# Mixer layer with attention, convolution, memory branch and two-level routed experts

A Trainium2 kernel in Tile, and a series of changes to it. Each change is traced through the code, then its result is given.

The first phase normalises 512 tokens, transposes them into `hh` and `hl`, and runs convolution, attention and memory branches whose projections are split float32r products that accumulate in PSUM. The output product then runs in eight blocks of 128 columns: while block `c` accumulates, `logits` and `back` handle block `c - 1`, adding router sums into the PSUM tile `lg` and storing the block's columns to `out` and `h2d`. The router picks two of 32 experts per token and builds token lists with one-hot matmuls; the expert loop then gathers rows on `G`, multiplies them by the weights of expert pairs, and adds the results into `out` by scatter. Weight chunks arrive ahead of use in the order of `seq` through `fetch`, which cycles over the 45 entries of `SLOTS`, many of them slots that earlier phases used. A tile gets its slot at its first write, after the slot's former tile is released, and the waits between conflicting accesses follow from the order of accesses in the code.

## The inputs

The reference program's inputs, by name, type and shape:

~~~text
x: float32 [1, 512, 1024]
mem: float32 [1, 256, 1024]
g_mix: float32 [1, 1024]
w_in: float32 [1, 1024, 5960]
b_gate: float32 [1, 3072]
g_qa: float32 [1, 64]
g_ka: float32 [1, 64]
g_idx_k: float32 [1, 64]
conv_w: float32 [1, 31, 1, 512]
conv_b: float32 [1, 512]
ln_g: float32 [1, 512]
ln_b: float32 [1, 512]
g_mem: float32 [1, 1024]
w_mem_kv: float32 [1, 1024, 1024]
g_qm: float32 [1, 128]
g_km: float32 [1, 128]
w_br_a: float32 [1, 512, 1024]
w_br_b: float32 [1, 512, 1024]
w_br_m: float32 [1, 512, 1024]
w_o: float32 [1, 1024, 1024]
g_ffn: float32 [1, 1024]
w_rg: float32 [1, 1024, 4]
b_rg: float32 [1, 4]
w_re: float32 [1, 1024, 32]
b_re: float32 [1, 32]
w_up: float32 [1, 32, 1024, 512]
w_down: float32 [1, 32, 256, 1024]
~~~

## The kernel

This version passes the check below. Parts that the changes do not touch are left out, as marked.

~~~python
from contextlib import ExitStack
import numpy as np
import concourse.bass as bass
import concourse.tile as tile
from concourse import mybir
F32 = mybir.dt.float32
F32R = mybir.dt.float32r
F16 = mybir.dt.float16
BF16 = mybir.dt.bfloat16
I32 = mybir.dt.int32
U32 = mybir.dt.uint32
AF = mybir.ActivationFunctionType
ALU = mybir.AluOpType
AX = mybir.AxisListType
PSUM = bass.MemoryType.PSUM
DRAM = bass.MemoryType.DRAM
P = 128
D = 1024
S = 512
NT = S // P
KD = D // P
NH = 8
HD = 64
CC = 512
CW = 31
NM = 256
MH = 4
NG = 4
EPG = 8
NE = 32
FF = 256
NW = NE // 2
CAP = 64
EPS = 1e-6
BIG = 1.0e30
GONE = -3.0e38
NPRE = 4
JX = 9
def pair(j):
    e = (j // EPG) * 2 * EPG + j % EPG
    return e, e + EPG
TURN = list(range(NPRE, NW)) + list(range(NPRE))
TURN.insert(TURN.index(JX) + 2, NW)
EARLY = [e for j in TURN[:NPRE] for e in pair(j)]
ENGS = (mybir.EngineType.Pool, mybir.EngineType.Activation, mybir.EngineType.PE,
        mybir.EngineType.DVE, mybir.EngineType.SP)
C_OFF = {}
# ... lines 48 to 52 left out
C_KEEP = C_OFF["ident"][0]
C_COLS = _n
S_OFF = {}
# ... lines 56 to 61 left out
S_COLS = _n
W_KEYS = ([(n, c) for c in range(4) for n in ("cg", "ca", "qm")] + [(n, k) for n in ("kv", "wo") for k in range(KD)]
          + [("pj", b, c) for b in range(3) for c in range(4)] + [("gt", b, c) for b in range(3) for c in range(8)]
          + [("rkv", i) for i in range(3)] + [(n, i) for n in ("rqi", "rqa") for i in range(4)])
RING = 3
SPLIT = 3
NFREE = 3
POOLED = 23
SLOTS = (["wn"] * NFREE + ["w3"] * 6 + ["w1"] * 6 + ["wx"] * 3 + ["ot"] * 4 + ["mg"] * 4
         + ["w"] * RING + ["wh", "wl", "xc", "wh", "wl", "wh", "wl"]
         + ["hw"] * 3 + ["hx"] * 2 + ["xc", "wg", "s5", "s5"])
AHEAD = 10
CONV_LOW = 1500
TOPK_LOW = 900
def build(nc, tc, I, O, dbg=None):
    V, A, G, T, SY = nc.vector, nc.scalar, nc.gpsimd, nc.tensor, nc.sync
    es = ExitStack()
    with es:
        cpool = es.enter_context(tc.tile_pool(name="cpool", bufs=1))
        wpool = es.enter_context(tc.tile_pool(name="wpool", bufs=RING))
        spool = es.enter_context(tc.tile_pool(name="spool", bufs=SPLIT))
        mpool = es.enter_context(tc.tile_pool(name="mpool", bufs=1))
        dpool = es.enter_context(tc.tile_pool(name="dpool", bufs=1, space=DRAM))
        h2d = dpool.tile([S, D], F32, name="h2d")
        def mark(label):
            if dbg and hasattr(dbg, "mark"):
                dbg.mark(label)
        xt0 = [mpool.tile([P, D], F32, name=f"x{t}", tag="mg", bufs=4) for t in range(NT)]
        p1a, p1b, pps = ExitStack(), ExitStack(), ExitStack()
        hp = es.enter_context(tc.tile_pool(name="hp", bufs=1, side="right"))
        bp = p1b.enter_context(tc.tile_pool(name="bp", bufs=1, side="right"))
        gp = p1a.enter_context(tc.tile_pool(name="gp", bufs=1))
        cst = cpool.tile([P, C_KEEP], F32, name="cst")
        csg = gp.tile([P, C_COLS - C_KEEP], F32, name="csg")
        sm = gp.tile([P, S_COLS], F32, name="sm")
        A.dma_start(sm[:, 0:2 * KD], I["sm"][:, 0:2 * KD])
        C = {k: cst[:, a:b] if b <= C_KEEP else csg[:, a - C_KEEP:b - C_KEEP] for k, (a, b) in C_OFF.items()}
        Q = {k: sm[:, a:b] for k, (a, b) in S_OFF.items()}
        ident = C["ident"]
        identr = cpool.tile([P, P], F32R, name="identr")
        tri16 = cpool.tile([P, 2 * P], BF16, name="tri16")
        nhalf = cpool.tile([P, 16], F32, name="nhalf")
        G.memset(nhalf, -0.5)
        def small(name, n, dt=F32, tag="small", bufs=16):
            return cpool.tile([P, n], dt, name=name, tag=tag, bufs=bufs)
        def split_into(wh, wl, w):
            A.copy(wh, w)
            V.tensor_sub(wl, w, wh.bitcast(F32))
        def raw_w(*key):
            w = wpool.tile([P, 1024], F32, name="w", tag="w")
            SY.dma_start(w, I["wp"][W_KEYS.index(key)])
            return w
        def split_w(w, n=1024):
            wh = spool.tile([P, 1024], F32R, name="wh", tag="wh")
            wl = spool.tile([P, 1024], F32R, name="wl", tag="wl")
            split_into(wh[:, :n], wl[:, :n], w[:, :n])
            return wh, wl
        def next_w(*key, n=1024):
            return split_w(raw_w(*key), n)
        def rsqrt(out, src, mul, add):
            V.tensor_scalar(out, src, mul, add, op0=ALU.mult, op1=ALU.add)
            G.tensor_tensor(out, out, nhalf[:, :out.shape[1]], op=ALU.pow)
        def evac_split(hi, lo, ps, scale=None):
            if scale is None:
                A.copy(hi, ps)
                V.tensor_sub(lo, ps, hi.bitcast(F32))
            else:
                A.activation(hi, ps, AF.Copy, scale=scale)
                V.scalar_tensor_tensor(lo, ps, scale, hi.bitcast(F32), op0=ALU.mult, op1=ALU.subtract)
        def mm3(ps, ah, al, bh, bl, first, last):
            T.matmul(ps, ah, bh, start=first, stop=False)
            T.matmul(ps, ah, bl, start=False, stop=False)
            T.matmul(ps, al, bh, start=False, stop=last)
        pp = pps.enter_context(tc.tile_pool(name="pp", bufs=1, space=PSUM))
        def mmt(name="mm"):
            return pp.tile([P, 512], F32, name=name, tag="mm", bufs=3)
        def pvt(name="pv"):
            return pp.tile([P, 512], F32, name=name, tag="pv", bufs=1)
        def sct(name="sc"):
            return pp.tile([P, 512], F32, name=name, tag="sc", bufs=2)
        def trt(dt=F32):
            return pp.tile([P, 512], dt, name="tr", tag="tr", bufs=2)
        BUFS = dict(A=8, B=8, gt=8, y=4, pt=5, ph=2, pl=2, ms=4)
        def g2(tag, name, dt=F32, shape=(P, 512)):
            pool = bp if tag in ("A", "B") else gp
            return pool.tile(list(shape), dt, name=name, tag=tag, bufs=BUFS[tag])
        def h_pairs(name):
            hi, lo = [], []
            for k in range(KD):
                if k >= 3:
                    x2 = hp.tile([P, 1024], F32R, name=f"{name}{k}", tag="hw" if k < 6 else "hx", bufs=3 if k < 6 else 2)
# ... lines 153 to 156 left out
                hi.append(hp.tile([P, 512], F32R, name=f"{name}h{k}", tag=tags[0], bufs=2 if k < 2 else 1))
                lo.append(hp.tile([P, 512], F32R, name=f"{name}l{k}", tag=tags[1], bufs=2 if k < 2 else 1))
            return hi, lo
        def ot_pair(name):
            return [[hp.tile([P, 2, S], F32R, name=f"{name}{v}{i}", tag="ot", bufs=4) for i in range(2)] for v in "hl"]
        conv_w = gp.tile([P, 4 * CW], F32, name="conv_wh")
        bgate = cpool.tile([P, 24], F32, name="bgate")
        lng = gp.tile([P, 8], F32, name="lng")
        gqk = gp.tile([P, 1], F32, name="gqk")
        b_r = cpool.tile([P, 36], F32, name="b_r")
        gwr = cpool.tile([P, KD * 36], F32, name="gwr")
        def rope_tables(g, name):
            t = gp.tile([P, NT, 4, 32], F32, name=name)
            cos = C["cos"].rearrange("p (t d) -> p t d", t=NT)
            sin = C["sin"].rearrange("p (t d) -> p t d", t=NT)
            g1 = g[:, None, 0:32].to_broadcast([P, NT, 32])
            g2_ = g[:, None, 32:64].to_broadcast([P, NT, 32])
            V.tensor_mul(t[:, :, 0, :], cos, g1)
            V.tensor_mul(t[:, :, 1, :], sin, g2_)
            V.tensor_mul(t[:, :, 2, :], cos, g2_)
            V.tensor_mul(t[:, :, 3, :], sin, g1)
            return t
        def sum_sq(ss, xt, on_act, tag="ms"):
            junk = g2(tag, "junk", BF16, (P, D))
            if on_act:
                A.activation(junk, xt, AF.Square, accum_out=ss)
            else:
                V.tensor_tensor_reduce(junk, xt, xt, scale=1.0, scalar=0.0, op0=ALU.mult, op1=ALU.add, accum_out=ss)
        mark("mem kv")
        kv_raw = [raw_w("kv", 0)]
        mx = [hp.tile([P, D], F32, name=f"m{i}", tag=("hx", "hw")[i // 2], bufs=2 + i // 2) for i in range(4)]
        SY.dma_start(mx[0], I["memt"][0])
        kv_raw.append(raw_w("kv", 1))
        SY.dma_start(mx[1], I["memt"][1])
        SY.dma_start(csg[:, 0:P], I["cst"][:, C_KEEP:C_KEEP + P])
        kv_raw.append(raw_w("kv", 2))
        mh = [g2("A", f"mh{k}", F32R) for k in range(4)]
        ml = [g2("A", f"ml{k}", F32R) for k in range(4)]
        for k in range(KD):
            o = (k % 2) * 256
            evac_split(mh[k // 2][:, o:o + 256], ml[k // 2][:, o:o + 256],
                       mx[k // 4][:, (k % 4) * 256:(k % 4 + 1) * 256], Q["g_mem"][:, k:k + 1])
        hh, hl = h_pairs("h")
        def transpose_x():
            for k in range(KD):
                ps = (trt if k % 2 == 0 else sct)()
                for t in range(NT):
                    T.transpose(ps[:, t * P:(t + 1) * P], xn[2 * t + k // 4][:, (k % 4) * P:(k % 4 + 1) * P], ident)
                evac_split(hh[k], hl[k], ps, Q["g_mix"][:, k:k + 1])
        kvp = [[mmt("kv00"), mmt("kv01")], [mmt("kv10"), pvt("kv11")]]
        xn, rm = [], []
        for k in range(KD):
            if k < NT:
                SY.dma_start(xt0[k], I["x"][k])
            elif k < NT + 2:
                SY.dma_start(mx[k - 2], I["mem"][k - NT])
            if k == 3:
                for t in range(NT):
                    ss = small("ss", 1)
                    sum_sq(ss, xt0[t], t != 1, "y")
                    rsqrt(ss, ss, 1.0 / D, EPS)
                    for i in range(2):
                        xn.append(g2("B", f"xn{t}{i}"))
                        V.tensor_scalar_mul(xn[-1], xt0[t][:, i * 512:(i + 1) * 512], ss)
            if k == 5:
                transpose_x()
            wh, wl = split_w(kv_raw[k] if k < RING else raw_w("kv", k))
            for m in range(2):
                o = (k % 2) * 256 + m * P
                ah, al = mh[k // 2][:, o:o + P], ml[k // 2][:, o:o + P]
                for n in range(2):
                    mm3(kvp[m][n], ah, al, wh[:, n * 512:(n + 1) * 512], wl[:, n * 512:(n + 1) * 512],
                        k == 0, k == KD - 1)
        SY.dma_start(sm[:, 2 * KD:], I["sm"][:, 2 * KD:])
        V.tensor_mul(gqk, Q["g_qm"], Q["g_km"])
        for m in range(2):
            rm.append(small("rm", 1, tag="rm", bufs=2))
            sum_sq(rm[m], mx[2 + m], True)
            rsqrt(rm[m], rm[m], 1.0 / D, EPS)
        vmh, vml, kn = [], [], []
# ... lines 237 to 260 left out
        def cm_unit(ps, wh, wl, rh=None, rl=None, parts=1):
            rh, rl = rh or hh, rl or hl
            n = len(rh)
            for i in range(parts):
                for a, b in ((wh, rh), (wl, rh), (wh, rl)):
                    for k in range(i * n // parts, (i + 1) * n // parts):
                        T.matmul(ps, a[:, k * P:(k + 1) * P], b[k], start=(a is wh and b is rh and k == 0),
                                 stop=(b is rl and k == n - 1))
        mark("conv")
        U = [gp.tile([P, CW - 1 + S], F32, name=f"u{c}", tag="u", bufs=4) for c in range(4)]
        Y = [None] * 4
        def conv_tap(c, j):
            w = conv_w[:, c * CW + j:c * CW + j + 1]
            if j == 0:
                Y[c] = g2("y", f"y{c}")
                V.tensor_scalar(Y[c], U[c][:, 0:S], w, Q["conv_b"][:, c:c + 1], op0=ALU.mult, op1=ALU.add)
            else:
                V.scalar_tensor_tensor(Y[c], U[c][:, j:j + S], w, Y[c], op0=ALU.mult, op1=ALU.add)
# ... lines 279 to 305 left out
        QM, PM = {}, {}
# ... lines 307 to 358 left out
        def gate_unit(b, c):
            ps = mmt("gate")
            cm_unit(ps, *next_w("gt", b, c))
            t = g2("gt", "gt")
            A.activation(t, ps, AF.Tanh, scale=0.5, bias=bgate[:, b * 8 + c:b * 8 + c + 1])
            return t
        MG = [None] * 4
        def merged(c):
            if MG[c // 2] is None:
                MG[c // 2] = mpool.tile([P, 1024], F32, name=f"mg{c // 2}", tag="mg", bufs=4)
            return MG[c // 2][:, (c % 2) * 512:(c % 2 + 1) * 512]
# ... lines 370 to 403 left out
        for i in range(NFREE):
            w = cpool.tile([P, 1024], F32, name="we", tag="wn", bufs=NFREE)
# ... lines 406 to 446 left out
        wix = gp.tile([P, 32], F32, name="wix")
# ... lines 448 to 500 left out
        QI = {}
# ... lines 502 to 507 left out
        def idx_scores(t):
            n = (t + 1) * P
            sc = gp.tile([P, CW - 1 + S], F32, name=f"score{t}", tag="u", bufs=4)[:, 0:n]
# ... lines 511 to 526 left out
        def topk(t):
            with tc.high_priority(offset=-TOPK_LOW):
                for r in range(16):
                    v8 = small(f"v8{t}", 8, tag="v8", bufs=4)
                    V.max(v8, sel[t])
                    V.match_replace(sel[t], v8, sel[t], GONE)
                V.tensor_scalar(sel[t], sel[t], GONE * 0.5, -BIG, op0=ALU.is_gt, op1=ALU.mult)
# ... lines 534 to 539 left out
        rsa = gp.tile([P, 32], F32, name="rsa")
        raws = tm_group(512, 2, range(NT), "rqa")
        QA = {}
# ... lines 543 to 584 left out
        PA = {}
# ... lines 586 to 652 left out
        ea = es.enter_context(tc.tile_pool(name="ea", bufs=1, reuse_waits="tile"))
        rp = es.enter_context(tc.tile_pool(name="rp", bufs=1, side="right", reuse_waits="tile"))
        at_pos = {}
        def expert_at(e):
            return nc.values_load(ordi[0:1, e:e + 1], engines=(mybir.EngineType.SP,), min_val=0, max_val=NE - 1,
                                  skip_runtime_bounds_check_because="an index of 32 values")
        def chunk(e, c):
            if e in EARLY:
                return I["we"][e, c]
            if e not in at_pos:
                at_pos[e] = expert_at(e)
            return I["we"][bass.ds(at_pos[e], 1), c].rearrange("o p n -> (o p) n")
        seq = []
        for j, last in zip(TURN + [None], [None] + TURN):
            if j is not None and j != NW:
                seq += [(e, c) for c in range(3) for e in pair(j)]
            if last is not None and last != NW:
                seq += [(e, 4 + f) for f in range(2) for e in pair(last)]
            if j is not None and j != NW:
                seq += [(e, 3) for e in pair(j)]
        pools = dict(wn=cpool, ot=hp, hw=hp, hx=hp, w3=rp, xc=rp, w1=ea, wx=ea, w=wpool, wh=spool, wl=spool, s5=ea, wg=ea, mg=mpool)
        slots = SLOTS
        bufs = {tag: slots.count(tag) for tag in slots}
        fetched, used = list(first_we), [0]
        def fetch(count, behind=None):
            for n in range(len(fetched), min(len(fetched) + count, len(seq))):
                tag = slots[n % len(slots)]
                w = pools[tag].tile([P, 1024], F32, name="we", tag=tag, bufs=bufs[tag])
                if behind is not None and tag in ("ot", "mg", "s5"):
                    G.tensor_copy(w[:, 0:1], behind[:, 0:1])
                e, c = seq[n]
                (G if n < NFREE + POOLED else SY).dma_start(w, chunk(e, c))
                fetched.append(w)
        def expert_raw(e, c):
            n = used[0]
            assert seq[n] == (e, c)
            used[0] += 1
            if len(fetched) <= n:
                fetch(n + 1 - len(fetched))
            w, fetched[n] = fetched[n], None
            return w
        def eat(tag, name, bufs=1, dt=F32):
            return ea.tile([P, 1024], dt, name=name, tag=tag, bufs=bufs)
        x_v = I["xt"].rearrange("k p n -> p k n")
        X = []
        for c in range(KD // 2):
            xt = rp.tile([P, 2, S], F32, name=f"xr{c}", tag="xc", bufs=2)
            SY.dma_start(xt, x_v[:, 2 * c:2 * c + 2])
            X.append(xt)
        wo_raw = [raw_w("wo", c) for c in range(KD)]
        gB = eat("wg", "gB")
        A.dma_start(gB, I["gf"].to_broadcast([P, D]))
        out_v = O["out"][0:S, :].rearrange("(t p) d -> p t d", p=P)
        h2d_v = h2d.rearrange("(t p) d -> p t d", p=P)
        fetch(12)
        lg = sct("lg")
        zz = eat("s4a", "zz")
        held = {"s4b": eat("s4b", "x1c", 2), "s5": eat("s5", "x1t", 2)}
        fetch(3)
        fetch(POOLED - 15, fetched[-1])
        V.memset(zz[:, 0:148], 0.0)
        T.matmul(lg[:, 0:148], zz[:, 0:P], zz[:, 0:148], start=True, stop=False)
        lists = pvt("lists")
        def back(c, xs):
            ps = trt()
            for t in range(NT):
                T.transpose(ps[:, t * P:(t + 1) * P], xs[:, t * P:(t + 1) * P], ident)
            ys = held.pop("s5", None) or eat("s5", "x1t", 2)
            if c < KD - 2:
                A.activation(xs[:, 512:1024], ps, AF.Square)
                V.reduce_sum(sqs[:, :, c], xs[:, 512:1024].rearrange("p (t d) -> p t d", t=NT), axis=AX.X)
            A.copy(ys[:, 0:512], ps)
            g = gB[:, None, c * P:(c + 1) * P].to_broadcast([P, NT, P])
            V.tensor_mul(ys[:, 512:1024].rearrange("p (t d) -> p t d", t=NT), ps.rearrange("p (t d) -> p t d", t=NT), g)
            y3 = ys.rearrange("p (s t d) -> p s t d", s=2, t=NT)
            (SY if c >= KD - 2 else A).dma_start(h2d_v[:, :, c * P:(c + 1) * P], y3[:, 1])
            A.dma_start(out_v[:, :, c * P:(c + 1) * P], y3[:, 0])
        sqs = ea.tile([P, NT, KD], F32, name="sqs")
        XS = [None] * KD
        def logits(c):
            xs = XS[c]
            for t in range(NT):
                T.matmul(lg[:, t * 36:(t + 1) * 36], xs[:, t * P:(t + 1) * P], gwr[:, c * 36:(c + 1) * 36],
                         start=False, stop=False)
            for t in range(NT):
                if c >= KD - 2:
                    T.matmul(lg[:, 144 + t:145 + t], xs[:, 512 + t * P:512 + (t + 1) * P], C["ones"][:, 0:1],
                             start=False, stop=(c == KD - 1 and t == NT - 1))
            return xs
        for c in range(KD):
            ps = mmt("wo")
            wh, wl = split_w(wo_raw[c])
            for k in range(KD):
                if c >= 1 and k == 4:
                    back(c - 1, logits(c - 1))
                mm3(ps, wh[:, k * P:(k + 1) * P], wl[:, k * P:(k + 1) * P], mgh[k], mgl[k], k == 0, k == KD - 1)
            xs = held.pop("s4b") if c == 1 else eat(("s4a", "s4b")[c % 2], "x1c", 1 + c % 2)
            V.tensor_add(xs[:, 0:512], ps, X[c // 2][:, c % 2])
            if c >= KD - 2:
                A.activation(xs[:, 512:1024], xs[:, 0:512], AF.Square)
            XS[c] = xs
        sq7 = small("sq7", NT)
        V.reduce_sum(sq7, sqs[:, :, 0:KD - 2], axis=AX.X)
        V.tensor_scalar(sq7, sq7, 1.0 / D, EPS, op0=ALU.mult, op1=ALU.add)
        xs = logits(KD - 1)
        back(KD - 1, xs)
        def busy_pe(n, x, w=ident):
            junk = mmt("junk")
            for _ in range(n):
                T.matmul(junk, w, x, start=True, stop=True)
        busy_pe(5, xs[:, 512:1024])
        fetch(AHEAD)
        mark("router")
        scr, taken = eat("wg", "scratch"), [0]
        def r3(name, *dims, at=None, dt=F32):
            n = int(np.prod(dims))
            if at is None:
                at = taken[0]
                taken[0] += n
            assert at + n <= 1024
            t_ = scr[:, at:at + n]
            if dt is not F32:
                t_ = t_.bitcast(dt)
            ax = " ".join(f"a{i}" for i in range(len(dims)))
            return t_, t_.rearrange(f"p ({ax}) -> p {ax}", **{f"a{i}": d_ for i, d_ in enumerate(dims)})
        rs = small("rsx", NT)
        V.scalar_tensor_tensor(rs, lg[:, 144:144 + NT], 1.0 / D, sq7, op0=ALU.mult, op1=ALU.add)
        G.tensor_tensor(rs, rs, nhalf[:, 0:NT], op=ALU.pow)
        _, L = r3("lgs", NT, 36)
# ... lines 782 to 784 left out
        V.reduce_max(gm1, L[:, :, 0:NG], axis=AX.X)
        d4f, d4 = r3("d4", NT, NG)
        V.tensor_sub(d4, L[:, :, 0:NG], gm1[:, :, None].to_broadcast([P, NT, NG]))
        _, pr = r3("pr", NT, NG)
        pm = small("pm", NT)
        V.scalar_tensor_tensor(pr, d4, 0.0, C["pri"][:, None, :].to_broadcast([P, NT, NG]), op0=ALU.is_equal, op1=ALU.mult)
        V.reduce_max(pm, pr, axis=AX.X)
        V.tensor_sub(pr, pr, pm[:, :, None].to_broadcast([P, NT, NG]))
        emf, em = r3("em", NT, NG, EPG)
        V.scalar_tensor_tensor(em, pr[:, :, :, None].to_broadcast([P, NT, NG, EPG]), BIG,
                               L[:, :, NG:36].rearrange("p t (g e) -> p t g e", g=NG), op0=ALU.mult, op1=ALU.add)
        v8f, v8 = r3("tv8", NT, 8)
        i8f, i8 = r3("ti8", NT, 8, dt=U32)
        for t in range(NT):
            V.max(v8[:, t, :], emf[:, t * NE:(t + 1) * NE])
        for t in range(NT):
            V.max_index(i8[:, t, :], v8[:, t, :], emf[:, t * NE:(t + 1) * NE])
        _, oh = r3("oh", NT, 2, NE)
        V.tensor_tensor(oh, C["iota32"][:, None, None, :].to_broadcast([P, NT, 2, NE]),
                        i8[:, :, 0:2, None].to_broadcast([P, NT, 2, NE]), op=ALU.is_equal)
        WS = ea.tile([P, NT * NE], BF16, name="wsum")
        V.tensor_add(WS.rearrange("p (t e) -> p t e", t=NT), oh[:, :, 0, :], oh[:, :, 1, :])
        R = sct("rank")
        T.matmul(R[:, 0:NT * NE], tri16[:, 0:P], WS, start=True, stop=False)
        for u in range(1, NT):
            T.matmul(R[:, u * NE:NT * NE], tri16[:, P:2 * P], WS[:, 0:(NT - u) * NE], start=False, stop=(u == NT - 1))
        V16 = ea.tile([P, 2 * NT, NE], F16, name="slot_tok")
        V.tensor_mul(V16.rearrange("p (t k) e -> p t k e", t=NT), oh,
                     C["tok"][:, :, None, None].to_broadcast([P, NT, 2, NE]))
        SLOT = cpool.tile([P, 2 * NT], F32, name="slot")
        rk_at = taken[0]
        _, rk = r3("rk", NT, 2, NE)
        V.tensor_mul(rk, oh, R[:, 0:NT * NE].rearrange("p (t e) -> p t e", t=NT)[:, :, None, :].to_broadcast([P, NT, 2, NE]))
        V.reduce_sum(SLOT.rearrange("p (t k) -> p t k", t=NT), rk, axis=AX.X)
        mark("lists")
        def one_hot(rt, sl):
            V.tensor_tensor(rt[:, 0:2 * NT * CAP].rearrange("p (i s) -> p i s", s=CAP),
                            C["iota"][:, None, 0:CAP].to_broadcast([P, 2 * NT, CAP]),
                            sl[:, :, None].to_broadcast([P, 2 * NT, CAP]), op=ALU.is_equal)
        def list_mm(ps, rt, val):
            for i in range(2 * NT):
                for h in range(2):
                    T.matmul(ps[h * CAP:(h + 1) * CAP], rt[:, i * CAP:(i + 1) * CAP], val(i, h),
                             start=(i == 0), stop=(i == 2 * NT - 1))
        V16v = V16.rearrange("p n (q h i) -> p n h q i", q=2, h=2)
        def token_lists(ps, rt):
            list_mm(ps[:, 0:NW].rearrange("p (q i) -> p q i", q=2), rt, lambda i, h: V16v[:, i, h])
        def slot_tokens(ps, pool, tag, n=NW):
            idx = pool.tile([P, n], I32, name=tag + "idx")
            V.tensor_scalar_add(idx, ps[:, 0:n], float(S))
            return idx
        def slot_scales(ps, pool, tag, n=NW):
            hr = pool.tile([P, n], F32, name=tag + "hr")
            V.tensor_copy(hr, ps[:, 0:n])
            wt = pool.tile([P, n], F32, name=tag + "wt")
            V.tensor_mul(wt, ps[:, n:2 * n], hr)
            return hr, wt
        RB = eat("s4b", "soh16", 2).bitcast(F16)
        one_hot(RB, SLOT)
        token_lists(lists, RB)
        first = slot_tokens(lists, ea, "f")
        zero = small("zero", 1)
        V.tensor_scalar(zero, first[:, 0:1], 0.0, None, op0=ALU.mult)
        SLOTL = cpool.tile([P, 2 * NT], F32, name="slotl")
        V.tensor_scalar_add(SLOTL, SLOT, zero)
        i8f2 = cpool.tile([P, NT, 2], F32, name="picks")
        V.tensor_scalar_add(i8f2, i8[:, :, 0:2], zero)
        cn = sct("count")
        for t in range(NT):
            T.matmul(cn[:, 0:NE], tri16[:, P:2 * P], WS[:, t * NE:(t + 1) * NE], start=(t == 0), stop=(t == NT - 1))
        key = small("key", NE, tag="key", bufs=4)
        V.scalar_tensor_tensor(key, cn[:, 0:NE], zero, C["tie"], op0=ALU.add, op1=ALU.add)
        e4f, e4 = r3("e4", NT, NG)
        A.activation(e4, d4, AF.Exp, bias=zero)
        dv, ex, se = small("dv", NT), small("ex", NT), small("se", NT)
        V.scalar_tensor_tensor(dv, v8[:, :, 1], zero, v8[:, :, 0], op0=ALU.add, op1=ALU.subtract)
        A.activation(ex, dv, AF.Exp)
        V.reduce_sum(se, e4, axis=AX.X)
        w2 = cpool.tile([P, NT, 2], F32, name="w2")
        V.scalar_tensor_tensor(w2[:, :, 0], ex, 1.0, se, op0=ALU.add, op1=ALU.mult)
        V.reciprocal(w2[:, :, 0], w2[:, :, 0])
        V.tensor_mul(w2[:, :, 1], w2[:, :, 0], ex)
# ... lines 867 to 869 left out
        eq = es.enter_context(tc.tile_pool(name="eq", bufs=1, space=PSUM, reuse_waits="tile"))
        def ht(tag, name, dt=F32):
            return hp.tile([P, 512], dt, name=name, tag=tag, bufs=2 if tag in ("xh", "xl") else 1)
        xg = [eat("s4a", "xg0", dt=F32R), eat("xg1", "xg1", dt=F32R)]
        for g in xg:
            G.memset(g.bitcast(F32), 0.0)
        def gather(j, ix, col=None):
            col = j if col is None else col
            G.indirect_dma_start(out=xg[j % len(xg)].bitcast(F32), out_offset=None, in_=h2d,
                                 in_offset=bass.IndirectOffsetOnAxis(ap=ix[:, col:col + 1], axis=0),
                                 bounds_check=S - 1, oob_is_err=False)
        XT = {}
        def order_experts():
            k8 = small("k8", 8)
            V.max(k8, key)
            most2, busyf = cpool.tile([P, 16], U32, name="most2"), small("busyf", 2)
            V.max_index(most2[:, 0:8], k8, key)
            V.tensor_copy(busyf[:, 0:1], most2[:, 0:1])
            g2x, gk = small("g2x", 2), small("gk", NE, tag="key", bufs=4)
            V.scalar_tensor_tensor(gk, C["iota32"], busyf[:, 0:1], C["grp"], op0=ALU.is_equal, op1=ALU.mult)
            V.reduce_max(g2x[:, 0:1], gk, axis=AX.X)
            other, k8b = small("other", NE, tag="key", bufs=4), small("k8b", 8)
            V.tensor_scalar(other, C["grp"], g2x[:, 0:1], -1024.0, op0=ALU.is_equal, op1=ALU.mult)
            V.tensor_add(other, other, key)
            V.max(k8b, other)
            V.max_index(most2[:, 8:16], k8b, other)
            V.tensor_copy(busyf[:, 1:2], most2[:, 8:9])
            V.scalar_tensor_tensor(gk, C["iota32"], busyf[:, 1:2], C["grp"], op0=ALU.is_equal, op1=ALU.mult)
            V.reduce_max(g2x[:, 1:2], gk, axis=AX.X)
            turn, dx = small("turn", 2), small("dx", 1)
            V.tensor_scalar(turn[:, 0:1], g2x[:, 0:1], 3.0, None, op0=ALU.is_equal)
            V.tensor_scalar(turn[:, 1:2], g2x[:, 1:2], 2.0, turn[:, 0:1], op0=ALU.is_equal, op1=ALU.max)
            V.tensor_sub(dx, busyf[:, 1:2], busyf[:, 0:1])
            V.tensor_mul(dx, dx, turn[:, 1:2])
            V.tensor_add(H2[:, 0:1], busyf[:, 0:1], dx)
            V.tensor_sub(H2[:, 1:2], busyf[:, 1:2], dx)
            ok, dd = cpool.tile([P, 2], F32, name="stays"), small("dd", 2)
            lk = small("lk", 2 * NE, tag="lk", bufs=1)
            V.tensor_copy(ORD, C["iota32"])
            for h in range(2):
                V.scalar_tensor_tensor(lk[:, h * NE:(h + 1) * NE], C["iota32"], H2[:, h:h + 1], C["late"], op0=ALU.is_equal, op1=ALU.mult)
            V.reduce_max(ok, lk.rearrange("p (h e) -> p h e", h=2), axis=AX.X)
            for h in range(2):
                V.scalar_tensor_tensor(dd[:, h:h + 1], H2[:, h:h + 1], -float(pair(JX)[h]), ok[:, h:h + 1], op0=ALU.add, op1=ALU.mult)
            for h in range(2):
                V.tensor_scalar_mul(lk[:, h * NE:(h + 1) * NE], lk[:, h * NE:(h + 1) * NE], dd[:, h:h + 1])
                V.tensor_sub(ORD, ORD, lk[:, h * NE:(h + 1) * NE])
                x = pair(JX)[h]
                V.tensor_add(ORD[:, x:x + 1], ORD[:, x:x + 1], dd[:, h:h + 1])
            V.tensor_copy(ordi, ORD)
            xr, far = small("xr", 12), small("far", 2)
            V.tensor_scalar(far, ok, C["far"], None, op0=ALU.mult)
            V.scalar_tensor_tensor(far, H2, 6.0 * P, far, op0=ALU.mult, op1=ALU.add)
            for h in range(2):
                V.tensor_scalar(xr[:, 6 * h:6 * h + 6], C["rows"], far[:, h:h + 1], None, op0=ALU.add)
            V.tensor_copy(xrow, xr)
        H2 = cpool.tile([P, 2], F32, name="h2x")
        ORD = cpool.tile([P, NE], F32, name="order")
        ordi = cpool.tile([P, NE], I32, name="ordi")
        xrow = cpool.tile([P, 12], I32, name="xrow")
        VT = ea.tile([P, 2 * NT, 2, NE], F32, name="slot_val")
        VTv = VT.rearrange("p n a (q h i) -> p n h a q i", q=2, h=2)
        def scale_lists(ps, rt):
            list_mm(ps[:, 0:2 * NW].rearrange("p (a q i) -> p a q i", a=2, q=2), rt, lambda i, h: VTv[:, i, h])
        def place():
            oht = hp.tile([P, 512], F32, name="oht", tag="ah", bufs=1)
            oh = oht[:, 0:2 * NT * NE].rearrange("p (t k e) -> p t k e", t=NT, k=2)
            V.tensor_tensor(oh, ORD[:, None, None, :].to_broadcast([P, NT, 2, NE]),
                            i8f2[:, :, :, None].to_broadcast([P, NT, 2, NE]), op=ALU.is_equal)
            V.tensor_add(WS.rearrange("p (t e) -> p t e", t=NT), oh[:, :, 0, :], oh[:, :, 1, :])
            V.tensor_mul(V16.rearrange("p (t k) e -> p t k e", t=NT), oh,
                         C["tok"][:, :, None, None].to_broadcast([P, NT, 2, NE]))
            lists = eq.tile([P, 512], F32, name="lists2", tag="dn", bufs=2)
            token_lists(lists, RB)
            midx = slot_tokens(lists, cpool, "m")
            v4 = VT.rearrange("p (t k) a e -> p t k a e", t=NT)
            V.tensor_mul(v4[:, :, :, 0, :], oh, rs[:, :, None, None].to_broadcast([P, NT, 2, NE]))
            V.tensor_mul(v4[:, :, :, 1, :], oh, w2[:, :, :, None].to_broadcast([P, NT, 2, NE]))
            RT = eat("s4b", "soh", 2)
            one_hot(RT, SLOTL)
            scales = eq.tile([P, 512], F32, name="scales", tag="dn", bufs=2)
            scale_lists(scales, RT)
            return (midx,) + slot_scales(scales, cpool, "m")
        mxi = cpool.tile([P, NW + 1], I32, name="mxi")
        SLOT2 = cpool.tile([P, 2 * NT], F32, name="slot2")
        def further():
            mkf = small("mk", 4 * NT, tag="mk", bufs=1)
            mk = mkf.rearrange("p (t k h) -> p t k h", t=NT, k=2)
            V.tensor_tensor(mk, i8f2[:, :, :, None].to_broadcast([P, NT, 2, 2]),
                            H2[:, None, None, :].to_broadcast([P, NT, 2, 2]), op=ALU.is_equal)
            m3 = mk.rearrange("p t k h -> p (t k) h")
            off, beyond = small("off", 2 * NT), small("beyond", 2 * NT)
            V.tensor_add(off, m3[:, :, 0], m3[:, :, 1])
            V.scalar_tensor_tensor(SLOT2, off, -float(CAP), SLOT, op0=ALU.mult, op1=ALU.add)
            V.tensor_scalar_add(beyond, SLOT, -float(CAP))
            X16 = cpool.tile([P, 2 * NT, 2], F16, name="xtok")
            V.tensor_mul(X16.rearrange("p (t k) h -> p t k h", t=NT), mk,
                         C["tok"][:, :, None, None].to_broadcast([P, NT, 2, 2]))
            XV = cpool.tile([P, 2 * NT, 2, 2], F32, name="xval")
# ... lines 969 to 971 left out
            XB = eat("s4b", "soh16x", 2).bitcast(F16)
            one_hot(XB, beyond)
            extra = eq.tile([P, FF], F32, name="extra", tag="at", bufs=2)
            list_mm(extra[:, 0:1], XB, lambda i, h: X16[:, i, h:h + 1])
            xl = (slot_tokens(extra, cpool, "x", 1),)
            XR = eat("s4b", "sohx", 2)
            one_hot(XR, beyond)
            extra = eq.tile([P, FF], F32, name="extra2", tag="at", bufs=2)
            list_mm(extra[:, 0:2], XR, lambda i, h: XV[:, i, h, :])
            xl += slot_scales(extra, cpool, "x", 1)
            cn = eq.tile([P, FF], F32, name="count2", tag="at", bufs=2)
            for t in range(NT):
                T.matmul(cn[:, 0:NE], tri16[:, P:2 * P], WS[:, t * NE:(t + 1) * NE], start=(t == 0), stop=(t == NT - 1))
            left = small("left", NE, tag="key", bufs=4)
            V.tensor_scalar(left, ORD, H2[:, 0:1], None, op0=ALU.is_equal)
# ... lines 987 to 995 left out
        def window_x(j, hold=None):
            xt = [ht("xh", "xt"), ht("xl", "xt")]
            for i in range(2):
                ps = eq.tile([P, 512], F32R, name="xtr", tag="tr", bufs=2)
                for k in range(4):
                    o = (4 * i + k) * P
                    T.transpose(ps[:, k * P:(k + 1) * P], xg[j % len(xg)][:, o:o + P], identr)
                (A.copy if i or j == 0 else V.tensor_copy)(xt[i], ps.bitcast(F32))
            return xt
        acts = ht("th", "acts")
        def activate(ps, lst, j, col=None):
            col = j if col is None else col
            hr, wt = lst[1][:, col:col + 1], lst[2][:, col:col + 1]
            ac = acts[:, (j % 2) * FF:(j % 2 + 1) * FF]
            A.activation(ac, ps[:, 0:FF], AF.Silu, scale=hr)
            V.scalar_tensor_tensor(ac, ps[:, FF:2 * FF], wt, ac, op0=ALU.mult, op1=ALU.mult)
            return ac
        def scatter(j, yp, ix, col=None):
            col = j if col is None else col
            y = eat("s4b", "y", 2)
            A.copy(y[:, 0:512], yp[0])
            V.tensor_copy(y[:, 512:1024], yp[1])
            G.indirect_dma_start(out=O["out"], out_offset=bass.IndirectOffsetOnAxis(ap=ix[:, col:col + 1], axis=0),
                                 in_=y, in_offset=None, bounds_check=S - 1, oob_is_err=False, compute_op=ALU.add)
        def up(xt, c, ws, ps):
            for i in range(2):
                k = 2 * c + i
                o = (k % 4) * P
                for h in range(2):
                    T.matmul(ps[h * CAP:(h + 1) * CAP], xt[k // 4][:, o + h * CAP:o + (h + 1) * CAP],
                             ws[h][:, i * 512:(i + 1) * 512], start=(k == 0), stop=(k == KD - 1))
        def act_t(ac, j):
            pt = eq.tile([P, FF], F32, name="atr", tag="at", bufs=2)
            for f in range(2):
                T.transpose(pt[:, f * P:(f + 1) * P], ac[:, f * P:(f + 1) * P], ident)
            at = acth[:, (j % 2) * FF:(j % 2 + 1) * FF]
            V.tensor_copy(at, pt)
            return at
        def down(at, f, ws, yp):
            for n in range(2):
                for h in range(2):
                    T.matmul(yp[n][h * CAP:(h + 1) * CAP], at[:, f * P + h * CAP:f * P + (h + 1) * CAP],
                             ws[h][:, n * 512:(n + 1) * 512], start=(f == 0), stop=(f == 1))
        def lists_of(b):
            j = TURN[b]
            return (xlist, 0) if j == NW else (mlist, j)
        def fill(b):
            if b <= NW:
                lst, col = ((first,), TURN[b]) if b < NPRE else lists_of(b)
                gather(b, lst[0], col)
        we_rows = I["we"].rearrange("e c p n -> (e c p) n")
        def again(c):
            for h in range(2):
                G.indirect_dma_start(out=kept[c][h], out_offset=None, in_=we_rows,
                                     in_offset=bass.IndirectOffsetOnAxis(ap=xrow[:, 6 * h + c:6 * h + c + 1], axis=0),
                                     bounds_check=NE * 6 * P - 1, oob_is_err=False)
        kept = {}
        def weights(b, c):
            j = TURN[b]
            if j == NW:
                return kept[c]
            ws = [expert_raw(e, c) for e in pair(j)]
            if j == JX:
                kept[c] = ws
            return ws
        def down_all(b):
            yp = [eq.tile([P, 512], F32, name=f"dn{n}", tag="dn", bufs=2) for n in range(2)]
            for f in range(2):
                down(AT[b], f, weights(b, 4 + f), yp)
            if TURN[b] == JX:
                for f in range(2):
                    again(4 + f)
            lst, col = lists_of(b)
            scatter(b, yp, lst[0], col)
        AC, AT = {}, {}
        fill(0)
        fill(1)
        fetch(min(len(slots), 2 * (6 * NPRE - 2)) - len(fetched), first)
        XT[0] = window_x(0)
        order_experts()
        fill(2)
        for b in range(NW + 1):
            ps = eq.tile([P, 512], F32, name="up", tag="up", bufs=2)
            for c in range(4):
                if b == 0 and c == 2:
                    mlist = place()
                    acth = ht("ah", "acth")
                if b == 1 and c == 1:
                    xlist = further()
                if c == 2:
                    if b >= 1:
                        AT[b - 1] = act_t(AC.pop(b - 1), b - 1)
                    if b + 1 <= NW:
                        XT[b + 1] = window_x(b + 1)
                    fill(b + 3)
                if c == 3 and b >= 1:
                    down_all(b - 1)
                up(XT[b], c, weights(b, c), ps)
# ... lines 1094 to 1097 left out
            AC[b] = activate(ps, lst, b, col)
        AT[NW] = act_t(AC.pop(NW), NW)
        down_all(NW)
        mark("overflow")
        def value(i):
            return nc.values_load(mxi[0:1, i:i + 1], min_val=0, max_val=S,
                                  skip_runtime_bounds_check_because="a count of at most 512 tokens")
        def extra_windows(j, sl):
            ids = [expert_at(e) for e in pair(j)]
            with tc.For_i(0, S // CAP - 1, 1):
                V.tensor_scalar_add(sl, sl, -float(CAP))
                ps = eq.tile([P, 512], F32, name="lists2", tag="tr", bufs=2)
# ... lines 1110 to 1114 left out
                ps = eq.tile([P, 512], F32, name="scales2", tag="tr", bufs=2)
# ... lines 1116 to 1120 left out
                ps = eq.tile([P, 512], F32, name="up", tag="up", bufs=2)
                def chunks(c):
                    ws = []
                    for e in ids:
                        w = rp.tile([P, 1024], F32, name="w3", tag="w3", bufs=6)
                        SY.dma_start(w, I["we"][bass.ds(e, 1), c].rearrange("o p n -> (o p) n"))
                        ws.append(w)
                    return ws
# ... lines 1129 to 1131 left out
                yp = [eq.tile([P, 512], F32, name=f"dn{n}", tag="dn", bufs=2) for n in range(2)]
# ... lines 1133 to 1136 left out
        with tc.If(most > CAP):
            for j in range(NW):
                cj = value(1 + j)
                with tc.If(cj > CAP):
                    sl = small("sl", 2 * NT, tag="sl", bufs=1)
                    V.tensor_copy(sl, SLOT2)
                    extra_windows(j, sl)
def layout(x, mem, g_mix, w_in, b_gate, g_qa, g_ka, g_idx_k, conv_w, conv_b, ln_g, ln_b, g_mem, w_mem_kv,
           g_qm, g_km, w_br_a, w_br_b, w_br_m, w_o, g_ffn, w_rg, b_rg, w_re, b_re, w_up, w_down):
    f = lambda a: np.ascontiguousarray(np.asarray(a))
    w_in = f(w_in)[0]
    wk = w_in.reshape(KD, P, -1).transpose(1, 0, 2)
    def cm(cols):
        return wk[:, :, cols].reshape(P, 1024)
# ... lines 1151 to 1166 left out
    def tm(name, idx, per):
        w = np.concatenate([wk[:, :, a:b] for a, b in idx], axis=2)
        for i, k in enumerate(range(0, KD, per)):
            c = w[:, k:k + per].reshape(P, -1)
            if c.shape[1] < 1024:
                c = np.concatenate([c, np.zeros((P, 1024 - c.shape[1]), np.float32)], axis=1)
            ch[name, i] = c
# ... lines 1174 to 1180 left out
    def col(a, n):
        return f(a)[0].reshape(n, P).T
    def row(a):
        a = f(a)[0]
        return np.broadcast_to(a, (P, a.shape[0]))
# ... lines 1186 to 1213 left out
def kernel(**inputs):
# ... lines 1215 to 1218 left out
    I = {k[3:]: nc.dram_tensor(k, v.shape, mybir.dt.from_np(v.dtype), kind="ExternalInput").ap()
         for k, v in arrays.items()}
    O = {"out": nc.dram_tensor("out", (S, D), F32, kind="ExternalOutput").ap()}
# ... lines 1222 to 1226 left out
~~~

## The check

Each version is built for the chip and then run in the instruction-level simulator with its race detector on. The run must end, and the outputs must be finite and agree with the reference within bounds. A version can fail by a data race (a PSUM bank conflict among them), a semaphore race, a deadlock, NaN or inf, wrong values, a read of memory that it has not written, or a refusal by the build. The simulator fills memory that was never written with NaN and refuses most reads of bytes that still belong to an earlier tile. Tile gives a tile its slot at its first write; tiles of one tag take their slots in the order in which the code first writes them, while other ready work may be reordered; a deadlock over slots is found when the kernel is built.

## Change 1, to the kernel above

~~~diff
--- before.py
+++ after.py
@@ -734,7 +734,6 @@
             for t in range(NT):
                 T.matmul(lg[:, t * 36:(t + 1) * 36], xs[:, t * P:(t + 1) * P], gwr[:, c * 36:(c + 1) * 36],
                          start=False, stop=False)
-            for t in range(NT):
                 if c >= KD - 2:
                     T.matmul(lg[:, 144 + t:145 + t], xs[:, 512 + t * P:512 + (t + 1) * P], C["ones"][:, 0:1],
                              start=False, stop=(c == KD - 1 and t == NT - 1))
@@ -746,7 +745,7 @@
                 if c >= 1 and k == 4:
                     back(c - 1, logits(c - 1))
                 mm3(ps, wh[:, k * P:(k + 1) * P], wl[:, k * P:(k + 1) * P], mgh[k], mgl[k], k == 0, k == KD - 1)
-            xs = held.pop("s4b") if c == 1 else eat(("s4a", "s4b")[c % 2], "x1c", 1 + c % 2)
+            xs = eat(("s4a", "s4b")[c % 2], "x1c", 1 + c % 2)
             V.tensor_add(xs[:, 0:512], ps, X[c // 2][:, c % 2])
             if c >= KD - 2:
                 A.activation(xs[:, 512:1024], xs[:, 0:512], AF.Square)
~~~

The change merges the two loops of `logits` into one, so that the logit and sum-of-squares matmuls into `lg` alternate, and gives the iteration `c == 1` a new `s4b` tile in place of `held.pop("s4b")`. Two things are to be checked: whether every column of `lg` accumulates its full sum in the new order, and whether the two `s4b` slots serve every tile of that tag.

`lg` is one [P, 512] F32 tile, a full 2 KiB bank. The matmul of `zz` with `start=True` writes zeros to columns 0 to 147, which sets their written-bits. Every later matmul into `lg` has `start=False`, and by the Trainium skill's PSUM page it then adds where the bit is set. Logits use columns 0 to 143 and the squares 144 to 147, so alternating them leaves each column's own order: eight additions per logit column, two (`c` = 6, 7) per squares column. The last one issued is still `t == NT - 1` of the squares, where `stop` is set.

The tile in `held["s4b"]` is never written now, so it takes no slot. The written `s4b` tiles are `c` = 1, 3, 5, 7, `RB`, `RT`, `XB`, `XR`, then the `y` tiles. Tile `c` is last read by `logits` and `back` of that block (and `busy_pe` for 7), `RB` by `place()` before `RT` is written, `RT` by `scale_lists` before `XB`. Each tile's reads therefore stand before the second tile after it is first written, which two slots cover.

Verdict: it passes the check.

Result: the version passed the check.

## Change 2, to the kernel above

~~~diff
--- before.py
+++ after.py
@@ -678,7 +678,7 @@
             for n in range(len(fetched), min(len(fetched) + count, len(seq))):
                 tag = slots[n % len(slots)]
                 w = pools[tag].tile([P, 1024], F32, name="we", tag=tag, bufs=bufs[tag])
-                if behind is not None and tag in ("ot", "mg", "s5"):
+                if behind is not None and tag == "s5":
                     G.tensor_copy(w[:, 0:1], behind[:, 0:1])
                 e, c = seq[n]
                 (G if n < NFREE + POOLED else SY).dma_start(w, chunk(e, c))
@@ -708,8 +708,7 @@
         lg = sct("lg")
         zz = eat("s4a", "zz")
         held = {"s4b": eat("s4b", "x1c", 2), "s5": eat("s5", "x1t", 2)}
-        fetch(3)
-        fetch(POOLED - 15, fetched[-1])
+        fetch(POOLED - 12)
         V.memset(zz[:, 0:148], 0.0)
         T.matmul(lg[:, 0:148], zz[:, 0:P], zz[:, 0:148], start=True, stop=False)
         lists = pvt("lists")
@@ -734,7 +733,6 @@
             for t in range(NT):
                 T.matmul(lg[:, t * 36:(t + 1) * 36], xs[:, t * P:(t + 1) * P], gwr[:, c * 36:(c + 1) * 36],
                          start=False, stop=False)
-            for t in range(NT):
                 if c >= KD - 2:
                     T.matmul(lg[:, 144 + t:145 + t], xs[:, 512 + t * P:512 + (t + 1) * P], C["ones"][:, 0:1],
                              start=False, stop=(c == KD - 1 and t == NT - 1))
@@ -802,6 +800,8 @@
         _, oh = r3("oh", NT, 2, NE)
         V.tensor_tensor(oh, C["iota32"][:, None, None, :].to_broadcast([P, NT, 2, NE]),
                         i8[:, :, 0:2, None].to_broadcast([P, NT, 2, NE]), op=ALU.is_equal)
+        i8f2 = cpool.tile([P, NT, 2], F32, name="picks")
+        V.tensor_copy(i8f2, i8[:, :, 0:2])
         WS = ea.tile([P, NT * NE], BF16, name="wsum")
         V.tensor_add(WS.rearrange("p (t e) -> p t e", t=NT), oh[:, :, 0, :], oh[:, :, 1, :])
         R = sct("rank")
@@ -843,21 +843,15 @@
         one_hot(RB, SLOT)
         token_lists(lists, RB)
         first = slot_tokens(lists, ea, "f")
-        zero = small("zero", 1)
-        V.tensor_scalar(zero, first[:, 0:1], 0.0, None, op0=ALU.mult)
-        SLOTL = cpool.tile([P, 2 * NT], F32, name="slotl")
-        V.tensor_scalar_add(SLOTL, SLOT, zero)
-        i8f2 = cpool.tile([P, NT, 2], F32, name="picks")
-        V.tensor_scalar_add(i8f2, i8[:, :, 0:2], zero)
         cn = sct("count")
         for t in range(NT):
             T.matmul(cn[:, 0:NE], tri16[:, P:2 * P], WS[:, t * NE:(t + 1) * NE], start=(t == 0), stop=(t == NT - 1))
         key = small("key", NE, tag="key", bufs=4)
-        V.scalar_tensor_tensor(key, cn[:, 0:NE], zero, C["tie"], op0=ALU.add, op1=ALU.add)
+        V.tensor_add(key, cn[:, 0:NE], C["tie"])
         e4f, e4 = r3("e4", NT, NG)
-        A.activation(e4, d4, AF.Exp, bias=zero)
+        A.activation(e4, d4, AF.Exp)
         dv, ex, se = small("dv", NT), small("ex", NT), small("se", NT)
-        V.scalar_tensor_tensor(dv, v8[:, :, 1], zero, v8[:, :, 0], op0=ALU.add, op1=ALU.subtract)
+        V.tensor_sub(dv, v8[:, :, 1], v8[:, :, 0])
         A.activation(ex, dv, AF.Exp)
         V.reduce_sum(se, e4, axis=AX.X)
         w2 = cpool.tile([P, NT, 2], F32, name="w2")
@@ -946,7 +940,7 @@
             V.tensor_mul(v4[:, :, :, 0, :], oh, rs[:, :, None, None].to_broadcast([P, NT, 2, NE]))
             V.tensor_mul(v4[:, :, :, 1, :], oh, w2[:, :, :, None].to_broadcast([P, NT, 2, NE]))
             RT = eat("s4b", "soh", 2)
-            one_hot(RT, SLOTL)
+            one_hot(RT, SLOT)
             scales = eq.tile([P, 512], F32, name="scales", tag="dn", bufs=2)
             scale_lists(scales, RT)
             return (midx,) + slot_scales(scales, cpool, "m")
@@ -1070,7 +1064,7 @@
         AC, AT = {}, {}
         fill(0)
         fill(1)
-        fetch(min(len(slots), 2 * (6 * NPRE - 2)) - len(fetched), first)
+        fetch(len(slots) - len(fetched), first)
         XT[0] = window_x(0)
         order_experts()
         fill(2)
~~~

The change drops the `zero` operands, limits `behind` to `s5`, merges two early fetches, joins the loops of `logits`, and sizes the later fetch by `len(slots)`. Two things are to be checked: whether fetches into `ot` and `mg` write only after the earlier tiles are released, and whether `ordi` is written before any `chunk` call reads it through `expert_at`.

`SLOTS` holds `ot` at positions 18 to 21 and `mg` at 22 to 25, four slots each. The first write of such a tile was `G.tensor_copy(w[:, 0:1], behind[:, 0:1])`; now it is the `dma_start`. Whichever instruction writes first takes the slot, and it waits for all accesses to the former tile. The copy added only a wait on another fetch, and `fetch(POOLED - 12)` brings the same 3 + 8 = 11 tiles. This place holds.

`len(slots)` is 45, while `2 * (6 * NPRE - 2)` is 44. `seq` opens with 8 chunks for turn 4 and 12 each for turns 5, 6 and 7, so positions 0 to 43 belong to experts in `EARLY`. The fetch with `first` now reaches `seq[44]`, which is `(16, 0)` from `pair(8)`. Expert 16 is not in `EARLY`, so `chunk` calls `expert_at`, which reads `ordi[0:1, 16:17]`. The write `V.tensor_copy(ordi, ORD)` is inside `order_experts()`, called two lines further down. Code order puts the read first, so nothing makes it wait, and it reads an `ordi` that was never written.

Verdict: it reads memory that it has not written, or goes out of bounds.

Result: the version read memory that it had not written, or went out of bounds.

~~~text
RuntimeError: Attempt to read data for sbuf tensor ordi_4855 (id: 778) accessed memory that's uninitialized
~~~

## Change 3, to the kernel above

~~~diff
--- before.py
+++ after.py
@@ -734,7 +734,6 @@
             for t in range(NT):
                 T.matmul(lg[:, t * 36:(t + 1) * 36], xs[:, t * P:(t + 1) * P], gwr[:, c * 36:(c + 1) * 36],
                          start=False, stop=False)
-            for t in range(NT):
                 if c >= KD - 2:
                     T.matmul(lg[:, 144 + t:145 + t], xs[:, 512 + t * P:512 + (t + 1) * P], C["ones"][:, 0:1],
                              start=False, stop=(c == KD - 1 and t == NT - 1))
@@ -802,6 +801,8 @@
         _, oh = r3("oh", NT, 2, NE)
         V.tensor_tensor(oh, C["iota32"][:, None, None, :].to_broadcast([P, NT, 2, NE]),
                         i8[:, :, 0:2, None].to_broadcast([P, NT, 2, NE]), op=ALU.is_equal)
+        i8f2 = cpool.tile([P, NT, 2], F32, name="picks")
+        V.tensor_copy(i8f2, i8[:, :, 0:2])
         WS = ea.tile([P, NT * NE], BF16, name="wsum")
         V.tensor_add(WS.rearrange("p (t e) -> p t e", t=NT), oh[:, :, 0, :], oh[:, :, 1, :])
         R = sct("rank")
@@ -843,21 +844,15 @@
         one_hot(RB, SLOT)
         token_lists(lists, RB)
         first = slot_tokens(lists, ea, "f")
-        zero = small("zero", 1)
-        V.tensor_scalar(zero, first[:, 0:1], 0.0, None, op0=ALU.mult)
-        SLOTL = cpool.tile([P, 2 * NT], F32, name="slotl")
-        V.tensor_scalar_add(SLOTL, SLOT, zero)
-        i8f2 = cpool.tile([P, NT, 2], F32, name="picks")
-        V.tensor_scalar_add(i8f2, i8[:, :, 0:2], zero)
         cn = sct("count")
         for t in range(NT):
             T.matmul(cn[:, 0:NE], tri16[:, P:2 * P], WS[:, t * NE:(t + 1) * NE], start=(t == 0), stop=(t == NT - 1))
         key = small("key", NE, tag="key", bufs=4)
-        V.scalar_tensor_tensor(key, cn[:, 0:NE], zero, C["tie"], op0=ALU.add, op1=ALU.add)
+        V.tensor_add(key, cn[:, 0:NE], C["tie"])
         e4f, e4 = r3("e4", NT, NG)
-        A.activation(e4, d4, AF.Exp, bias=zero)
+        A.activation(e4, d4, AF.Exp)
         dv, ex, se = small("dv", NT), small("ex", NT), small("se", NT)
-        V.scalar_tensor_tensor(dv, v8[:, :, 1], zero, v8[:, :, 0], op0=ALU.add, op1=ALU.subtract)
+        V.tensor_sub(dv, v8[:, :, 1], v8[:, :, 0])
         A.activation(ex, dv, AF.Exp)
         V.reduce_sum(se, e4, axis=AX.X)
         w2 = cpool.tile([P, NT, 2], F32, name="w2")
@@ -946,7 +941,7 @@
             V.tensor_mul(v4[:, :, :, 0, :], oh, rs[:, :, None, None].to_broadcast([P, NT, 2, NE]))
             V.tensor_mul(v4[:, :, :, 1, :], oh, w2[:, :, :, None].to_broadcast([P, NT, 2, NE]))
             RT = eat("s4b", "soh", 2)
-            one_hot(RT, SLOTL)
+            one_hot(RT, SLOT)
             scales = eq.tile([P, 512], F32, name="scales", tag="dn", bufs=2)
             scale_lists(scales, RT)
             return (midx,) + slot_scales(scales, cpool, "m")
@@ -1070,7 +1065,7 @@
         AC, AT = {}, {}
         fill(0)
         fill(1)
-        fetch(min(len(slots), 2 * (6 * NPRE - 2)) - len(fetched), first)
+        fetch(len(slots) - len(fetched), first)
         XT[0] = window_x(0)
         order_experts()
         fill(2)
~~~

The change joins the two loops of `logits`, replaces the operations that used `zero` with plain ones, fills `i8f2` earlier, and sizes the fetch before `order_experts()` by `len(slots)` alone. Two things are to be checked: whether every expert index that this fetch loads from `ordi` has been written by then, and whether `SLOT`, `i8f2` and `key` hold the values their readers need.

`SLOTS` has 3 + 6 + 6 + 3 + 4 + 4 + 3 + 7 + 3 + 2 + 4 = 45 entries, so the fetch now runs up to `seq[44]`. In `seq`, turn 4 gives 8 chunks and turns 5, 6 and 7 give 6 + 4 + 2 = 12 each. Positions 0 to 43 thus belong to experts in `EARLY`, for which `chunk` returns `I["we"][e, c]`. Position 44 is `(16, 0)`, the first chunk of `pair(8)`. There `chunk` calls `expert_at(16)`, and `nc.values_load` reads element 16 of `ordi`. That tile is filled by `V.tensor_copy(ordi, ORD)` in `order_experts()`, which is called after the fetch. Dependencies follow code order, so the load waits for no write.

`zero` was `first[:, 0:1]` times 0.0, so it added 0. `SLOT` comes from one `reduce_sum`, and `RT` compares the same numbers. `i8f2` is copied after all four `max_index` results exist, and `key` is still the counts plus `C["tie"]`. These values are right, yet the expert index is taken from bytes of `ordi` that nothing has written.

Verdict: it reads memory that it has not written, or goes out of bounds.

Result: the version read memory that it had not written, or went out of bounds.

~~~text
RuntimeError: Attempt to read data for sbuf tensor ordi_4863 (id: 778) accessed memory that's uninitialized
~~~
